# A change to a kernel

A Trainium2 kernel in Tile. Each change is traced through the code before it is run; then its result is given, and at the end why.

## The inputs

From the reference program:

~~~python
D_MODEL = 1024
BATCH = 1
SEQ = 512
DEPTH = 1
CHUNK = 64
EPS = 1e-6
POOL_WINDOWS = (2, 4, 8, 16)
POOL_WIDTH = D_MODEL
POOL_GROUP = POOL_WIDTH // len(POOL_WINDOWS)
LRU_WIDTH = D_MODEL
LRU_BLOCKS = 16
LRU_BLOCK = LRU_WIDTH // LRU_BLOCKS
CONV_WIDTH = 4
LRU_C = 8.0
SB_HEADS = 8
SB_HEAD_DIM = 128
SB_WIDTH = SB_HEADS * SB_HEAD_DIM
Q_BLOCK = 128
N_BRANCH = 3
IN_COLS = POOL_WIDTH + LRU_WIDTH + 3 * SB_WIDTH + N_BRANCH * D_MODEL
D_FF = ((8 * D_MODEL + 3 * 256 - 1) // (3 * 256)) * 256
kernel_name = "hybrid_pool_rglru_stickbreak_block"
_drawn_inputs = setup_inputs
def setup_inputs(seed: int = 0) -> dict:
    key = jax.random.key(seed)
    ks = jax.random.split(key, 24)
    f32 = jnp.float32
    nrm = lambda k, shape, s: jax.random.normal(k, shape, f32) * s
    u = jax.random.uniform(ks[13], (DEPTH, LRU_WIDTH), f32, minval=0.9, maxval=0.999)
    p = u ** (1.0 / LRU_C)
    lru_lambda = jnp.log(p) - jnp.log1p(-p)
    return {
        "x": nrm(ks[0], (BATCH, SEQ, D_MODEL), 1.0),
        "norm_mix": 1.0 + nrm(ks[1], (DEPTH, D_MODEL), 0.02),
        "w_in": nrm(ks[2], (DEPTH, D_MODEL, IN_COLS), D_MODEL ** -0.5),
        "b_gate": nrm(ks[3], (DEPTH, N_BRANCH * D_MODEL), 0.01),
        "w_pool": nrm(ks[4], (DEPTH, len(POOL_WINDOWS), POOL_GROUP, POOL_GROUP), POOL_GROUP ** -0.5),
        "pool_scale": 1.0 + nrm(ks[5], (DEPTH, POOL_WIDTH), 0.1),
        "conv_w": nrm(ks[6], (DEPTH, CONV_WIDTH, LRU_WIDTH), CONV_WIDTH ** -0.5),
        "conv_b": nrm(ks[7], (DEPTH, LRU_WIDTH), 0.01),
        "w_rg": nrm(ks[8], (DEPTH, LRU_BLOCKS, LRU_BLOCK, LRU_BLOCK), LRU_BLOCK ** -0.5),
        "b_rg": nrm(ks[9], (DEPTH, LRU_WIDTH), 0.01),
        "w_ig": nrm(ks[10], (DEPTH, LRU_BLOCKS, LRU_BLOCK, LRU_BLOCK), LRU_BLOCK ** -0.5),
        "b_ig": nrm(ks[11], (DEPTH, LRU_WIDTH), 0.01),
        "lru_lambda": lru_lambda,
        "q_norm": 1.0 + nrm(ks[14], (DEPTH, SB_HEAD_DIM), 0.02),
        "k_norm": 1.0 + nrm(ks[15], (DEPTH, SB_HEAD_DIM), 0.02),
        "w_branch": nrm(ks[16], (DEPTH, N_BRANCH, D_MODEL, D_MODEL), D_MODEL ** -0.5),
        "w_out": nrm(ks[17], (DEPTH, D_MODEL, D_MODEL), D_MODEL ** -0.5),
        "norm_ffn": 1.0 + nrm(ks[18], (DEPTH, D_MODEL), 0.02),
        "w_ffn_gate": nrm(ks[19], (DEPTH, D_MODEL, D_FF), D_MODEL ** -0.5),
        "w_ffn_up": nrm(ks[20], (DEPTH, D_MODEL, D_FF), D_MODEL ** -0.5),
        "w_ffn_down": nrm(ks[21], (DEPTH, D_FF, D_MODEL), D_FF ** -0.5),
    }
def setup_inputs(seed=0):
    import zlib
    import numpy as np
    out = dict(_drawn_inputs(seed))
    spreads = {}
    factors = {'norm_mix': 3.849,
     'b_gate': 8.0,
     'b_rg': 56.405,
     'b_ig': 48.043,
     'q_norm': 8.0,
     'k_norm': 8.0,
     'norm_ffn': 4.571,
     'conv_b': 6.204}
    for name, (base, spread) in spreads.items():
        noise = np.random.default_rng([zlib.crc32(name.encode()), seed]).standard_normal(out[name].shape)
        drawn = base * np.exp(spread * noise) if base else spread * noise
        out[name] = __import__('jax').numpy.asarray(drawn.astype(out[name].dtype))
    for name, factor in factors.items():
        out[name] = (out[name] * factor).astype(out[name].dtype)
    return out
~~~

## The kernel

This version passes the check below. Parts that the changes do not touch are left out, as marked.

~~~python
from contextlib import ExitStack
import concourse.bass as bass
import concourse.tile as tile
from concourse import mybir
from concourse.masks import make_identity
from concourse._compat import with_exitstack
F32 = mybir.dt.float32
F32R = mybir.dt.float32r
BF16 = mybir.dt.bfloat16
AF = mybir.ActivationFunctionType
ALU = mybir.AluOpType
AX = mybir.AxisListType
PSUM = bass.MemoryType.PSUM
P = 128
S = 512
D = 1024
KT = D // P
NS = S // P
DFF = 2816
NF = DFF // P
EPS = 1e-6
# ... lines 22 to 24 left out
VEC_SIZES = [
    ("norm_mix", 8), ("b_gate", 24), ("pool_scale", 8), ("conv_w", 32), ("conv_b", 8),
    ("b_rg", 8), ("b_ig", 8), ("lru_lambda", 8), ("q_norm", 1), ("k_norm", 1), ("norm_ffn", 8),
]
VOFF = {}
_o = 0
for _n, _s in VEC_SIZES:
    VOFF[_n] = _o
    _o += _s
NV = _o
ZSEG = {3: (0, 512), 0: (512, 128), 2: (640, 384), 1: (1024, 256)}
ZW = 1280
WTSEG = {0: (0, 0, 4), 1: (512, 1, 3), 3: (896, 2, 2), 2: (1152, 2, 2)}
WTW = 1408
@with_exitstack
def layer_kernel(ctx: ExitStack, tc: tile.TileContext, x, xt, vecs, w_in, w_pool, w_rg, w_ig,
                 w_branch, w_out, w_fg, w_fu, w_fd, out):
    nc = tc.nc
    act = nc.scalar.activation
    dve = nc.vector
    cst = ctx.enter_context(tc.tile_pool(name="cst", bufs=1))
    wp = ctx.enter_context(tc.tile_pool(name="wp", bufs=3))
    mp = ctx.enter_context(tc.tile_pool(name="mp", bufs=8))
    specs = []
    def cols(ap, k0, nk, c0, nc_):
        return ap[k0 * P:(k0 + nk) * P, c0:c0 + nc_].rearrange("(k p) c -> p k c", p=P)
    def add_chunk256(key, ap, c0):
        specs.append((key + (0,), cols(ap, 0, 4, c0, 256), 4, 256))
        specs.append((key + (1,), cols(ap, 4, 4, c0, 256), 4, 256))
    def add_qkv(g):
        for t in range(3):
            add_chunk256(("qkv", g, t), w_in, 2048 + t * 1024 + g * 256)
    def add_gate(br, c):
# ... lines 58 to 68 stand in the diff
        add_gate(1, c)
        add_branch(1, c)
    add_qkv(1)
    for c in range(2, 4):
        add_gate(1, c)
# ... lines 74 to 83 stand in the diff
        add_chunk256(("fg", c), w_fg, c * 256)
        add_chunk256(("fu", c), w_fu, c * 256)
    for e in range(2):
        for k in range(NF // 2):
            specs.append((("fd", e, k), cols(w_fd, 2 * k, 2, e * 512, 512), 2, 512))
    ready = {}
    state = {"i": 0}
    def load_split(src, shape, name, hl_alloc, dma_only=False):
        raw = wp.tile(shape, F32, tag="raw", name="raw" + name)
        nc.sync.dma_start(raw, src)
        hi, lo = hl_alloc(name)
        def split():
            act(hi, raw, AF.Copy)
            dve.tensor_tensor(lo, raw, hi.bitcast(F32), ALU.subtract)
        if dma_only:
            return hi, lo, split
        split()
        return hi, lo
    def emit_next():
        i = state["i"]
        if i >= len(specs):
            return
        key, src, a, b = specs[i]
        state["i"] = i + 1
        ready[key] = load_split(src, [P, a, b], str(i), lambda n: (
            wp.tile([P, a, b], F32R, tag="whi", name="whi" + n),
            wp.tile([P, a, b], F32R, tag="wlo", name="wlo" + n)))
    def weights(*key):
        while key not in ready:
            emit_next()
        while len(ready) < 3 and state["i"] < len(specs):
            emit_next()
        return ready.pop(key)
    def mm3(ps, lh, ll, rh, rl, start, stop):
        nc.tensor.matmul(ps, lh, rh, start=start, stop=False)
        nc.tensor.matmul(ps, lh, rl, start=False, stop=False)
        nc.tensor.matmul(ps, ll, rh, start=False, stop=stop)
    vt = cst.tile([P, NV], F32, tag="vt", name="vt")
    nc.sync.dma_start(vt, vecs)
    def vcol(name, i=0):
        o = VOFF[name] + i
        return vt[:, o:o + 1]
    idn = cst.tile([P, P], F32, tag="idn", name="idn")
    make_identity(nc, idn)
    ones = cst.tile([P, P], F32, tag="ones", name="ones")
    nc.gpsimd.memset(ones, 1.0)
    def rsqrt(y, ms, n, sfx):
        t = cst.tile([P, n], F32, tag="rsq" + sfx, name="rsq" + sfx)
        act(t, ms, AF.Ln)
        act(t, t, AF.Exp, scale=-0.5)
        dve.tensor_tensor(y, t, t, ALU.mult)
        dve.tensor_tensor(y, y, ms, ALU.mult)
# ... lines 136 to 157 stand in the diff
            hl = slot_r(f"hl{k}")
            gcol = vcol("norm_mix", k)
# ... lines 160 to 170 stand in the diff
        make_identity(nc, idb)
        mask = cst.tile([P, P], BF16, tag="mask", name="mask")
        nc.gpsimd.memset(mask, 0.0)
        nc.gpsimd.affine_select(out=mask, in_=mask, compare_op=ALU.is_gt, fill=NEG, base=0,
                                pattern=[[-1, P]], channel_multiplier=1)
        invpos = cst.tile([P, 16], F32, tag="invpos", name="invpos")
        for i in range(16):
            nc.gpsimd.memset(invpos[:, i:i + 1], 1.0 / (i + 1))
        wth = ap1.tile([P, WTW], F32R, tag="wth", name="wth")
        wtl = ap1.tile([P, WTW], F32R, tag="wtl", name="wtl")
        zpad = slice(WTSEG[3][0], WTSEG[3][0] + P)
        nc.gpsimd.memset(wth[:, zpad].bitcast(F32), 0.0)
        nc.gpsimd.memset(wtl[:, zpad].bitcast(F32), 0.0)
        rx16 = cst.tile([P, 16], F32, tag="rx16", name="rx16")
        rx2 = cst.tile([P, 16], F32, tag="rx2", name="rx2")
# ... lines 186 to 200 stand in the diff
                dg = slot(f"dg{s}")
                dve.tensor_scalar(dg[:, 0:P], idn, rx[:, s:s + 1], None, ALU.mult)
                nc.tensor.matmul(ps[:, s * P:(s + 1) * P], ones, dg[:, 0:P], start=True, stop=True)
            dve.tensor_copy(rb, ps)
            for t in range(2):
                for j in range(2):
                    dve.tensor_copy(rx16.rearrange("p (t s j) -> p t s j", t=2, j=2)[:, t, :, j], rx)
            dve.tensor_tensor(rx2, rx16, rx16, ALU.mult)
            dve.tensor_scalar(rx2, rx2, 1.0 / HD, None, ALU.mult)
        qg = cst.tile([P, 1], F32, tag="qg", name="qg")
        dve.tensor_scalar(qg, vcol("q_norm"), QSCALE, None, ALU.mult)
        lam = vt[:, VOFF["lru_lambda"]:VOFF["lru_lambda"] + 8]
        lt = [cst.tile([P, 8], F32, tag=f"lt{i}", name=f"lt{i}") for i in range(5)]
        nlam, eb, ex, s2, acc = lt
        dve.tensor_scalar(nlam, lam, -1.0, None, ALU.mult)
        dve.tensor_tensor(ex, nlam, lam, ALU.min)
        nc.gpsimd.memset(eb, 2.718281828459045)
        nc.gpsimd.tensor_tensor(ex, eb, ex, ALU.pow)
        dve.tensor_scalar(s2, ex, 2.0, None, ALU.add)
        dve.reciprocal(s2, s2)
        dve.tensor_tensor(ex, ex, s2, ALU.mult)
        dve.tensor_tensor(s2, ex, ex, ALU.mult)
        dve.tensor_scalar(acc, s2, 1.0 / 17, 1.0 / 15, ALU.mult, ALU.add)
        for n in (13, 11, 9, 7, 5, 3, 1):
            dve.tensor_tensor(acc, acc, s2, ALU.mult)
            dve.tensor_scalar(acc, acc, 1.0 / n, None, ALU.add)
        dve.tensor_tensor(acc, acc, ex, ALU.mult)
        dve.tensor_scalar(nlam, nlam, 0.0, 0.5, ALU.max, ALU.mult)
        dve.tensor_tensor(acc, acc, nlam, ALU.add)
        cpos = cst.tile([P, 8], F32, tag="cpos", name="cpos")
# ... lines 231 to 254 stand in the diff
            for half in range(2):
                wh, wl = weights(*key, half)
                for h in range(2):
                    for s in (2 * h, 2 * h + 1):
                        ts_ = slice(s * P, (s + 1) * P)
                        for kk in range(4):
                            k = 4 * half + kk
                            mm3(pss[h][:, s % 2, :], ht[k][0][:, ts_], ht[k][1][:, ts_],
                                wh[:, kk, :], wl[:, kk, :], k == 0 and s % 2 == 0,
                                k == KT - 1 and s % 2 == 1)
                    tick(nticks)
            return pss
        ypool = []
        pool_p = {}
        pool_w = {}
        def load_pool_weights(h):
            raw = wp.tile([P, 4, 256], F32, tag="raw", name=f"rawp{h}")
            nc.sync.dma_start(raw, w_pool[2 * h:2 * h + 2].rearrange("g (k p) c -> p (g k) c", p=P))
            hi = ap1.tile([P, 4, 256], F32R, tag="lhr", name=f"wph{h}", bufs=1)
            lo = ap1.tile([P, 4, 256], F32R, tag="llr", name=f"wpl{h}", bufs=1)
# ... lines 275 to 291 stand in the diff
                dve.tensor_copy(nxt[:, 0:sh], prev[:, 0:sh])
                dve.tensor_tensor(nxt[:, sh:], prev[:, sh:], prev[:, 0:S - sh], ALU.add)
                prev = nxt
                sh *= 2
            dve.scalar_tensor_tensor(prev[:, 0:w - 1], prev[:, 0:w - 1], float(w),
                                     invpos[:, 0:w - 1], ALU.mult, ALU.mult)
            dve.scalar_tensor_tensor(u, prev, 1.0 / w, u, ALU.mult, ALU.subtract)
            ph = slot_r(f"ph{g}{j}")
            pl = slot_r(f"pl{g}{j}")
            act(ph, u, AF.Copy)
            dve.tensor_tensor(pl, u, ph.bitcast(F32), ALU.subtract)
            pool_p.setdefault(g, []).append((ph, pl))
        def pool_back(g, j):
            wh, wl = pool_w[g // 2]
            hl = pool_p[g]
            ps = paux.tile([P, S], F32, tag="aux", name=f"pps{g}{j}")
            for kk in range(2):
                k = 2 * (g % 2) + kk
                cs = slice(j * P, (j + 1) * P)
                mm3(ps, wh[:, k, cs], wl[:, k, cs], hl[kk][0], hl[kk][1], kk == 0, kk == 1)
            yh = slot_r(f"yph{g}{j}")
            yl = slot_r(f"ypl{g}{j}")
            sc = vcol("pool_scale", 2 * g + j)
# ... lines 315 to 333 stand in the diff
                gt = slot(f"gt{br}{c}{j}")
                dve.tensor_tensor(gt, pss[j], rb, ALU.mult)
# ... lines 336 to 351 stand in the diff
            nc.gpsimd.memset(raw, 0.0)
            bd = src.rearrange("(t two) i j -> two i t j", two=2)
            for two in range(2):
                q = slice(64 * two, 64 * two + 64)
                nc.sync.dma_start(raw[q, :, q], bd[two])
            hi = ap1.tile([P, 8, P], F32R, tag="lh" + nm, name="lh" + nm)
            lo = ap1.tile([P, 8, P], F32R, tag="ll" + nm, name="ll" + nm)
            act(hi, raw, AF.Copy)
            dve.tensor_tensor(lo, raw, hi.bitcast(F32), ALU.subtract)
# ... lines 361 to 366 stand in the diff
                dve.scalar_tensor_tensor(xc[:, d:], u[:, 0:S - d], vcol("conv_w", 8 * (3 - d) + ct),
                                         xc[:, d:], ALU.mult, ALU.add)
            xh = slot_r(f"xch{ct}")
            xl = slot_r(f"xcl{ct}")
            act(xh, xc, AF.Copy)
            dve.tensor_tensor(xl, xc, xh.bitcast(F32), ALU.subtract)
            lru[ct] = [xc, xh, xl]
        def lru_gates(ct):
            xc, xh, xl = lru[ct]
            res = []
            for (hi, lo), bn, nm in ((lw[0], "b_rg", "r"), (lw[1], "b_ig", "i")):
                ps = paux.tile([P, S], F32, tag="aux", name=f"lg{nm}{ct}")
                mm3(ps, hi[:, ct, :], lo[:, ct, :], xh, xl, True, True)
                t = slot(f"lt{nm}{ct}")
                act(t, ps, AF.Sigmoid, bias=vcol(bn, ct))
                res.append(t)
            r, ig = res
            dve.tensor_tensor(ig, ig, xc, ALU.mult)
            lru[ct] = [r, ig]
        def lru_tanh(cts):
            for ct in cts:
                t = slot(f"th{ct}")
                act(t, lru[ct][0], AF.Tanh, scale=cpos[:, ct:ct + 1])
                lru[ct].append(t)
        def lru_exp(cts):
            for ct in cts:
                r = lru[ct][0]
                act(r, r, AF.Exp, scale=cneg[:, ct:ct + 1])
        def lru_sqrt(cts):
            for ct in cts:
                s_ = slot(f"sq{ct}")
                act(s_, lru[ct][2], AF.Sqrt)
                lru[ct].append(s_)
        ylru = {}
        def lru_scan(ct):
            e, ix, t, s_ = lru.pop(ct)
            dve.scalar_tensor_tensor(t, e, 1.0, t, ALU.add, ALU.mult)
            dve.tensor_scalar(t, t, -1.0, 1.0, ALU.mult, ALU.add)
            dve.scalar_tensor_tensor(s_, t, 1.0, s_, ALU.add, ALU.mult)
            dve.tensor_tensor(s_, s_, ix, ALU.mult)
# ... lines 407 to 434 stand in the diff
            rs = ap1.tile([P, 16], F32, tag="ars", name=f"ars{g}", bufs=2)
            for t in range(2):
                pss = tok_chunk(("qkv", g, t), nticks)
                for h in range(2):
                    act(qk[:, t, 2 * h:2 * h + 2, :], pss[h], AF.Copy)
                    sq = slot(f"sq{g}{t}{h}")
                    act(sq, pss[h].rearrange("p a b -> p (a b)"), AF.Square)
                    dve.tensor_reduce(ssq[:, 8 * t + 4 * h:8 * t + 4 * h + 4],
                                      sq.rearrange("p (a b) -> p a b", b=HD), AX.X, ALU.add)
            dve.tensor_tensor(ssq, ssq, rx2, ALU.mult)
            dve.tensor_scalar(ssq, ssq, EPS, None, ALU.add)
            rsqrt(rs, ssq, 16, f"q{g}")
            dve.tensor_tensor(rs, rs, rx16, ALU.mult)
            pss = tok_chunk(("qkv", g, 2), nticks)
            v = []
            for h in range(2):
                vh = slot_r(f"v{g}{h}h")
                vl = slot_r(f"v{g}{h}l")
                for i in range(2):
                    rc = rx[:, 2 * h + i:2 * h + i + 1]
                    c = slice(256 * i, 256 * i + 256)
                    act(vh[:, c], pss[h][:, i, :], AF.Copy, scale=rc)
                    dve.scalar_tensor_tensor(vl[:, c], pss[h][:, i, :], rc, vh[:, c].bitcast(F32),
                                             ALU.mult, ALU.subtract)
                v.append((vh, vl))
            return qk, v, rs
        def head_tasks(g, j, qk, v, rs):
            h = 2 * g + j
            st = {}
            def scale():
                for t in range(2):
                    blk = qk[:, t, :, j * HD:(j + 1) * HD]
                    r = rs.rearrange("p (t s j) -> p t s j", t=2, j=2)[:, t, :, j:j + 1]
                    dve.tensor_tensor(blk, blk, r.to_broadcast([P, NS, HD]), ALU.mult)
            def trans():
                for t, gcol in ((0, qg), (1, vcol("k_norm"))):
                    pt = paux.tile([P, S], F32, tag="aux", name=f"pq{h}{t}")
                    for s in range(NS):
                        nc.tensor.transpose(pt[:, s * P:(s + 1) * P],
                                            qk[:, t, s, j * HD:(j + 1) * HD], idn)
                    a = slot_r(f"qkh{h}{t}")
                    b = slot_r(f"qkl{h}{t}")
                    act(a, pt, AF.Copy, scale=gcol)
                    dve.scalar_tensor_tensor(b, pt, gcol, a.bitcast(F32), ALU.mult, ALU.subtract)
                    st[t] = (a, b)
            def scores():
# ... lines 481 to 483 left out
                for i in (3, 0, 2, 1):
                    c0, n = ZSEG[i]
                    ii = slice(i * P, (i + 1) * P)
                    w = max(n, 256)
                    mm3(z[:, c0:c0 + w], qh[:, ii], ql[:, ii], kh[:, 0:w], kl[:, 0:w], True, False)
                    nc.tensor.matmul(z[:, c0 + n - P:c0 + n], idb, mask, start=False, stop=True)
                A = ap1.tile([P, ZW], F32, tag="A", name=f"A{h}", bufs=2)
                zz = z[:, 0:ZW]
                act(A, zz, AF.Abs)
                act(A, A, AF.Exp, scale=-1.0)
                act(A, A, AF.Ln, bias=1.0)
                dve.scalar_tensor_tensor(A, zz, 0.0, A, ALU.max, ALU.add)
                for c0, n in ZSEG.values():
                    seg = A[:, c0:c0 + n][:, ::-1]
                    dve.tensor_tensor_scan(seg, ones[:, 0:1].to_broadcast([P, n]), seg, 0.0,
                                           ALU.mult, ALU.add)
                dve.tensor_tensor(A, zz, A, ALU.subtract)
                st["A"] = A
            def expw():
                A = st["A"]
                act(A, A, AF.Exp)
            def wtrans():
                A = st["A"]
                for c0, blocks in ((0, [(i, 0) for i in range(4)]),
                                   (512, [(i, 1) for i in range(1, 4)]),
                                   (1024, [(3, 3), (2, 2), (3, 2)])):
                    pt = paux.tile([P, S], F32, tag="aux", name=f"pw{h}_{c0}")
                    for n, (i, k) in enumerate(blocks):
                        zc = ZSEG[i][0] + k * P
                        nc.tensor.transpose(pt[:, n * P:(n + 1) * P], A[:, zc:zc + P], idn)
                    n = len(blocks) * P
                    act(wth[:, c0:c0 + n], pt[:, 0:n], AF.Copy)
                    dve.tensor_tensor(wtl[:, c0:c0 + n], pt[:, 0:n], wth[:, c0:c0 + n].bitcast(F32),
                                      ALU.subtract)
            def yout():
                ps = paux.tile([P, S], F32, tag="aux", name=f"py{h}")
                for n, k in enumerate((0, 1, 2, 3)):
                    c0, q0, nq = WTSEG[k]
                    vh, vl = v[k // 2]
# ... lines 523 to 531 stand in the diff
            nop = lambda: None
            bg.extend([a[0], a[1], b[0], a[2], b[1], nop, nop, a[3], nop, a[4], b[2], a[5],
                       nop, nop, b[3], nop, b[4], nop, b[5]])
        def gate_branch(br, cs):
            for c in cs:
                gts = gate_evac(br, c, chan_chunk(("gate", br, c), ht, 1))
                merge(br, c, chan_chunk(("br", br, c), ylru_hl, 1), gts)
        queue_attention(0, *qkv_group(0, 1))
        ylru_hl = [split_hl(ylru.pop(ct), f"yl{ct}") for ct in range(KT)]
        gate_branch(1, (0, 1))
# ... lines 542 to 594 stand in the diff
                t = mp.tile([P, S], F32, tag="m", name=f"x1{s}{e}")
                dve.tensor_tensor(t, ps, xr, ALU.add)
                x1[s][e] = t
                xn = scratch(f"xn{s}{e}")
                act(xn, t, AF.Square, accum_out=ssq2[:, s, e:e + 1])
                x1n[s, e] = xn
            c = slice(s, s + 1)
            dve.tensor_tensor(ms2[:, c], ssq2[:, s, 0:1], ssq2[:, s, 1:2], ALU.add)
            dve.tensor_scalar(ms2[:, c], ms2[:, c], 1.0 / D, EPS, ALU.mult, ALU.add)
            rsqrt(rs2[:, c], ms2[:, c], 1, f"b{s}")
            for e in range(2):
                dve.tensor_scalar(x1n[s, e], x1[s][e], rs2[:, c], None, ALU.mult)
        def h2_half(hf):
            hs = slice(256 * hf, 256 * hf + 256)
            for kp in range(KT // 2):
                pt = pp.tile([P, 2, 256], F32, tag="mm", name=f"pt2_{hf}{kp}")
                for i in range(2):
                    k = 2 * kp + i
                    for s in (2 * hf, 2 * hf + 1):
                        nc.tensor.transpose(pt[:, i, (s % 2) * P:(s % 2 + 1) * P],
                                            x1n[s, k // 4][:, (k % 4) * P:(k % 4 + 1) * P], idn)
                for i in range(2):
                    k = 2 * kp + i
                    gcol = vcol("norm_ffn", k)
                    hh, hl = h2[k]
                    act(hh[:, hs], pt[:, i, :], AF.Copy, scale=gcol)
                    dve.scalar_tensor_tensor(hl[:, hs], pt[:, i, :], gcol, hh[:, hs].bitcast(F32),
                                             ALU.mult, ALU.subtract)
        for s in range(NS):
            out_proj(s)
# ... lines 625 to 631 stand in the diff
                    ts_ = slice(s * P, (s + 1) * P)
                    for kk in range(2):
                        k = 2 * kc + kk
                        mm3(pss[s], lhs[k][0][:, ts_], lhs[k][1][:, ts_], wh[:, kk, :], wl[:, kk, :],
                            k == 0, k == nk - 1)
            for s in range(NS):
                finish(e, s, pss[s])
        acts = []
# ... lines 640 to 646 stand in the diff
                    hs = slice(256 * hf, 256 * hf + 256) if split else slice(0, S)
                    for half in range(2):
                        if hf == 0:
                            ww[half] = weights(nm, c, half)
                        wh, wl = ww[half]
                        for j in range(2):
                            cs = slice(j * P, (j + 1) * P)
                            for kk in range(4):
                                k = 4 * half + kk
                                mm3(pss[nm][j][:, hs], wh[:, kk, cs], wl[:, kk, cs],
                                    h2[k][0][:, hs], h2[k][1][:, hs], k == 0, k == KT - 1)
                    if split and hf == 0:
                        h2_half(1)
            for j in range(2):
                sg = scratch(f"sg{c}{j}")
                act(sg, pss["fg"][j], AF.Silu)
                dve.tensor_tensor(sg, sg, pss["fu"][j], ALU.mult)
                h = slot_r(f"ah{c}{j}")
                l = slot_r(f"al{c}{j}")
                act(h, sg, AF.Copy)
                dve.tensor_tensor(l, sg, h.bitcast(F32), ALU.subtract)
                acts.append((h, l))
        def finish_out(e, s, ps):
            o = scratch(f"o{e}{s}")
            dve.tensor_tensor(o, ps, x1[s][e], ALU.add)
            nc.sync.dma_start(out[s * P:(s + 1) * P, e * 512:(e + 1) * 512], o)
        for e in range(2):
            tok_proj("fd", e, NF, acts, finish_out)
_INS = ["x", "xt", "vecs", "w_in", "w_pool", "w_rg", "w_ig", "w_branch", "w_out",
        "w_ffn_gate", "w_ffn_up", "w_ffn_down"]
def kernel(**inputs):
    import numpy as _np
# ... lines 679 to 683 left out
    lay = {n: inputs[n][0] for n in _INS if n not in ("xt", "vecs")}
    lay["xt"] = inputs["x"][0].T
    lay["vecs"] = _np.concatenate([inputs[n].reshape(-1, P) for n, _ in VEC_SIZES]).T
    arrays, args = {}, []
    for name in _INS:
        a = _np.ascontiguousarray(lay[name])
        arrays[f"in_{name}_dram"] = a
        args.append(nc.dram_tensor(f"in_{name}_dram", a.shape, _mybir.dt.from_np(a.dtype),
                                   kind="ExternalInput").ap())
    o = nc.dram_tensor("out_0_dram", (1, S, D), F32, kind="ExternalOutput").ap()
# ... lines 694 to 697 left out
~~~

## The check

Each version is built for the chip and then run in the instruction-level simulator with its race detector on. The run must end, and the outputs must be finite and agree with the reference within bounds. A version can fail by a data race, a semaphore race, a deadlock, NaN or inf, wrong values, a read of memory that it has not written, or a refusal by the build. The simulator fills memory that was never written with NaN and refuses most reads of bytes that still belong to an earlier tile. Tile gives a tile its slot at its first write; tiles of one tag take their slots in the order in which the code first writes them, while other ready work may be reordered; a deadlock over slots is found when the kernel is built.

## Change 1, to the kernel above

~~~diff
--- before.py
+++ after.py
@@ -58,11 +58,22 @@
         add_chunk256(("gate", br, c), w_in, 5120 + br * 1024 + c * 256)
     def add_branch(br, c):
         add_chunk256(("br", br, c), w_branch[br], c * 256)
-    for g in range(4):
+    def add_pool(g):
         add_chunk256(("pool", g), w_in, g * 256)
-    for c in range(4):
+    def add_lru(c):
         add_chunk256(("lru", c), w_in, 1024 + c * 256)
-        add_gate(0, c)
+    add_pool(0)
+    add_pool(1)
+    add_gate(0, 0)
+    add_pool(2)
+    add_gate(0, 1)
+    add_pool(3)
+    add_gate(0, 2)
+    add_lru(0)
+    add_branch(0, 0)
+    add_gate(0, 3)
+    for c in range(1, 4):
+        add_lru(c)
         add_branch(0, c)
     add_qkv(0)
     for c in range(2):
@@ -74,10 +85,9 @@
         add_branch(1, c)
     add_qkv(2)
     add_gate(2, 0)
-    add_gate(2, 1)
     add_qkv(3)
-    add_gate(2, 2)
-    add_gate(2, 3)
+    for c in range(1, 4):
+        add_gate(2, c)
     for c in range(4):
         add_branch(2, c)
     for c in range(NF // 2):
@@ -136,22 +146,55 @@
         dve.tensor_scalar(y, y, -0.5, 1.5, ALU.mult, ALU.add)
         dve.tensor_tensor(y, y, t, ALU.mult)
     merged = []
+    sp = ctx.enter_context(tc.tile_pool(name="sp", bufs=52))
+    pmm = ctx.enter_context(tc.tile_pool(name="pmm", bufs=3, space=PSUM))
+    def slot(name, dt=F32):
+        return sp.tile([P, S], dt, tag="s", name=name)
+    def slot_r(name):
+        return slot(name, F32R)
+    def split_hl(src, nm):
+        h = slot_r(nm + "h")
+        l = slot_r(nm + "l")
+        act(h, src, AF.Copy)
+        dve.tensor_tensor(l, src, h.bitcast(F32), ALU.subtract)
+        return h, l
+    bg = []
+    def tick(n=1):
+        for _ in range(n):
+            if bg:
+                bg.pop(0)()
+    def chan_chunk(key, rhs, nticks=0):
+        pss = [pmm.tile([P, S], F32, tag="mm", name="ps_" + "_".join(map(str, key)) + f"_{j}")
+               for j in range(2)]
+        for half in range(2):
+            wh, wl = weights(*key, half)
+            for j in range(2):
+                for kk in range(4):
+                    k = 4 * half + kk
+                    cs = slice(j * P, (j + 1) * P)
+                    mm3(pss[j], wh[:, kk, cs], wl[:, kk, cs], rhs[k][0], rhs[k][1],
+                        k == 0, k == KT - 1)
+                tick(nticks)
+        return pss
+    def merge(br, c, pss, gts):
+        for j in range(2):
+            if br == 0:
+                m = mp.tile([P, S], F32, tag="m", name=f"m{c}{j}")
+                dve.tensor_tensor(m, pss[j], gts[j], ALU.mult)
+                merged.append(m)
+            else:
+                m = merged[2 * c + j]
+                dve.tensor_tensor(gts[j], pss[j], gts[j], ALU.mult)
+                dve.tensor_tensor(m, m, gts[j], ALU.add)
     with ExitStack() as mix:
-        sp = mix.enter_context(tc.tile_pool(name="sp", bufs=52))
         ap1 = mix.enter_context(tc.tile_pool(name="ap1", bufs=1))
-        pmm = mix.enter_context(tc.tile_pool(name="pmm", bufs=3, space=PSUM))
         pz = mix.enter_context(tc.tile_pool(name="pz", bufs=1, space=PSUM))
         paux = mix.enter_context(tc.tile_pool(name="paux", bufs=2, space=PSUM))
-        def slot(name, dt=F32):
-            return sp.tile([P, S], dt, tag="s", name=name)
-        def slot_r(name):
-            return slot(name, F32R)
+        xta = ap1.tile([P, 4, S], F32, tag="qk", name="xta", bufs=1)
+        xtb = [ap1.tile([P, 2, S], F32, tag="A", name=f"xtb{i}", bufs=2) for i in range(2)]
+        xts = [xta[:, k, :] for k in range(4)] + [xtb[k // 2][:, k % 2, :] for k in range(4)]
         def load_xt(k):
-            t = slot(f"xt{k}")
-            nc.sync.dma_start(t, xt[k * P:(k + 1) * P, :])
-            return t
-        emit_next()
-        xts = [load_xt(k) for k in range(4)]
+            nc.sync.dma_start(xts[k], xt[k * P:(k + 1) * P, :])
         ht = []
         def make_h(k):
             hh = slot_r(f"hh{k}")
@@ -160,11 +203,13 @@
             act(hh, xts[k], AF.Copy, scale=gcol)
             dve.scalar_tensor_tensor(hl, xts[k], gcol, hh.bitcast(F32), ALU.mult, ALU.subtract)
             ht.append((hh, hl))
+        emit_next()
         for k in range(4):
+            load_xt(k)
             make_h(k)
         emit_next()
-        xts += [load_xt(k) for k in range(4, KT)]
         for k in range(4, KT):
+            load_xt(k)
             make_h(k)
         emit_next()
         idb = cst.tile([P, P], BF16, tag="idb", name="idb")
@@ -186,15 +231,14 @@
         rx = cst.tile([P, NS], F32, tag="rx", name="rx")
         rb = ap1.tile([P, S], F32, tag="rb", name="rb")
         def input_rms():
-            ssq = cst.tile([P, NS, 2], F32, tag="ssqa", name="ssqa")
+            ssq = cst.tile([P, NS], F32, tag="ssqa", name="ssqa")
             ms = cst.tile([P, NS], F32, tag="msa", name="msa")
-            for s in range(NS):
-                for j in range(2):
-                    t = slot(f"x{s}{j}")
-                    nc.sync.dma_start(t, x[s * P:(s + 1) * P, j * 512:(j + 1) * 512])
-                    act(t, t, AF.Square, accum_out=ssq[:, s, j:j + 1])
-            dve.tensor_tensor(ms, ssq[:, :, 0], ssq[:, :, 1], ALU.add)
-            dve.tensor_scalar(ms, ms, 1.0 / D, EPS, ALU.mult, ALU.add)
+            xa = ap1.tile([P, 2, D], F32, tag="qk", name="xa", bufs=1)
+            xb = [ap1.tile([P, D], F32, tag="A", name=f"xb{i}", bufs=2) for i in range(2)]
+            for s, t in enumerate([xa[:, 0, :], xa[:, 1, :], xb[0], xb[1]]):
+                nc.sync.dma_start(t, x[s * P:(s + 1) * P, :])
+                act(t, t, AF.Square, accum_out=ssq[:, s:s + 1])
+            dve.tensor_scalar(ms, ssq, 1.0 / D, EPS, ALU.mult, ALU.add)
             rsqrt(rx, ms, NS, "a")
             ps = paux.tile([P, S], F32, tag="aux", name="rbps")
             for s in range(NS):
@@ -231,24 +275,6 @@
         cneg = cst.tile([P, 8], F32, tag="cneg", name="cneg")
         dve.tensor_scalar(cpos, acc, 8.0, None, ALU.mult)
         dve.tensor_scalar(cneg, acc, -16.0, None, ALU.mult)
-        bg = []
-        def tick(n=1):
-            for _ in range(n):
-                if bg:
-                    bg.pop(0)()
-        def chan_chunk(key, rhs, nticks=0):
-            pss = [pmm.tile([P, S], F32, tag="mm", name="ps_" + "_".join(map(str, key)) + f"_{j}")
-                   for j in range(2)]
-            for half in range(2):
-                wh, wl = weights(*key, half)
-                for j in range(2):
-                    for kk in range(4):
-                        k = 4 * half + kk
-                        cs = slice(j * P, (j + 1) * P)
-                        mm3(pss[j], wh[:, kk, cs], wl[:, kk, cs], rhs[k][0], rhs[k][1],
-                            k == 0, k == KT - 1)
-                    tick(nticks)
-            return pss
         def tok_chunk(key, nticks=0):
             pss = [pmm.tile([P, 2, 256], F32, tag="mm", name="ps_" + "_".join(map(str, key)) + f"_{j}")
                    for j in range(2)]
@@ -275,17 +301,13 @@
             act(hi, raw, AF.Copy)
             dve.tensor_tensor(lo, raw, hi.bitcast(F32), ALU.subtract)
             pool_w[h] = (hi, lo)
-        def evac_u(ps, name, early=False):
+        def evac_u(ps, name):
             u = slot(name)
-            if early:
-                act(u, ps, AF.Copy)
-                return u
-            dve.tensor_tensor(u, ps, rb, ALU.mult)
+            act(u, ps, AF.Copy)
             return u
-        def pool_mean(g, j, u, early):
+        def pool_mean(g, j, u):
             w = 2 << g
-            if early:
-                dve.tensor_tensor(u, u, rb, ALU.mult)
+            dve.tensor_tensor(u, u, rb, ALU.mult)
             prev, sh = u, 1
             while sh < w:
                 nxt = slot(f"pw{g}{j}{sh}")
@@ -315,19 +337,13 @@
             act(yh, ps, AF.Copy, scale=sc)
             dve.scalar_tensor_tensor(yl, ps, sc, yh.bitcast(F32), ALU.mult, ALU.subtract)
             ypool.append((yh, yl))
-        for g in range(4):
-            early = g < 2
+        def pool_chunk(g):
             pss = chan_chunk(("pool", g), ht, 1)
-            us = [evac_u(pss[j], f"up{g}{j}", early) for j in range(2)]
-            if g == 0:
-                load_pool_weights(0)
-                input_rms()
-            if g == 2:
-                load_pool_weights(1)
+            us = [evac_u(pss[j], f"up{g}{j}") for j in range(2)]
             for j in range(2):
-                bg.append(lambda g=g, j=j, u=us[j], early=early: pool_mean(g, j, u, early))
+                bg.append(lambda j=j, u=us[j]: pool_mean(g, j, u))
             for j in range(2):
-                bg.append(lambda g=g, j=j: pool_back(g, j))
+                bg.append(lambda j=j: pool_back(g, j))
         def gate_evac(br, c, pss):
             gts = []
             for j in range(2):
@@ -336,16 +352,6 @@
                 act(gt, gt, AF.Sigmoid, bias=vcol("b_gate", 8 * br + 2 * c + j))
                 gts.append(gt)
             return gts
-        def merge(br, c, pss, gts):
-            for j in range(2):
-                if br == 0:
-                    m = mp.tile([P, S], F32, tag="m", name=f"m{c}{j}")
-                    dve.tensor_tensor(m, pss[j], gts[j], ALU.mult)
-                    merged.append(m)
-                else:
-                    m = merged[2 * c + j]
-                    dve.tensor_tensor(gts[j], pss[j], gts[j], ALU.mult)
-                    dve.tensor_tensor(m, m, gts[j], ALU.add)
         lw = []
         for nm, src in (("r", w_rg), ("i", w_ig)):
             raw = wp.tile([P, 8, P], F32, tag="raw", name="rawl" + nm)
@@ -361,6 +367,7 @@
             lw.append((hi, lo))
         lru = {}
         def lru_conv(ct, u):
+            dve.tensor_tensor(u, u, rb, ALU.mult)
             xc = slot(f"xc{ct}")
             dve.tensor_scalar(xc, u, vcol("conv_w", 24 + ct), vcol("conv_b", ct), ALU.mult, ALU.add)
             for d in range(1, 4):
@@ -407,28 +414,41 @@
             h = slot(f"h{ct}")
             dve.tensor_tensor_scan(h, t, s_, 0.0, ALU.mult, ALU.add)
             ylru[ct] = h
-        def split_hl(src, nm):
-            h = slot_r(nm + "h")
-            l = slot_r(nm + "l")
-            act(h, src, AF.Copy)
-            dve.tensor_tensor(l, src, h.bitcast(F32), ALU.subtract)
-            return h, l
-        for c in range(4):
+        def lru_chunk(c):
             pss = chan_chunk(("lru", c), ht, 1)
             for j in range(2):
                 u = evac_u(pss[j], f"lu{c}{j}")
                 bg.append(lambda ct=2 * c + j, u=u: lru_conv(ct, u))
             for j in range(2):
                 bg.append(lambda ct=2 * c + j: lru_gates(ct))
-            if c % 2 == 1:
-                cts = list(range(2 * c - 2, 2 * c + 2))
-                for f in (lru_tanh, lru_exp, lru_sqrt):
-                    bg.append(lambda f=f, cts=cts: f(cts))
-                for ct in cts:
-                    bg.append(lambda ct=ct: lru_scan(ct))
-            gts = gate_evac(0, c, chan_chunk(("gate", 0, c), ht, 1))
-            merge(0, c, chan_chunk(("br", 0, c), ypool, 1), gts)
+            cts = (2 * c, 2 * c + 1)
+            for f in (lru_tanh, lru_exp, lru_sqrt):
+                bg.append(lambda f=f: f(cts))
+            for ct in cts:
+                bg.append(lambda ct=ct: lru_scan(ct))
+        g0 = {}
+        def gate0(c):
+            g0[c] = gate_evac(0, c, chan_chunk(("gate", 0, c), ht, 1))
+        def branch0(c):
+            merge(0, c, chan_chunk(("br", 0, c), ypool, 1), g0.pop(c))
+        pool_chunk(0)
+        load_pool_weights(0)
+        input_rms()
+        pool_chunk(1)
+        gate0(0)
+        bg.append(lambda: load_pool_weights(1))
+        pool_chunk(2)
+        gate0(1)
+        pool_chunk(3)
+        gate0(2)
+        lru_chunk(0)
+        branch0(0)
+        gate0(3)
+        for c in range(1, 4):
+            lru_chunk(c)
+            branch0(c)
         ysb = {}
+        ysb_hl = {}
         def qkv_group(g, nticks):
             qk = ap1.tile([P, 2, NS, 256], F32, tag="qk", name=f"qk{g}", bufs=1)
             ssq = ap1.tile([P, 16], F32, tag="assq", name=f"assq{g}", bufs=2)
@@ -523,9 +543,12 @@
                     vs = slice((k % 2) * 256 + j * HD, (k % 2) * 256 + (j + 1) * HD)
                     ws = slice(c0, c0 + nq * P)
                     mm3(ps[:, q0 * P:], vh[:, vs], vl[:, vs], wth[:, ws], wtl[:, ws], n == 0, n == 3)
-                y = slot(f"ysb{h}")
-                dve.tensor_copy(y, ps)
-                ysb[h] = y
+                if g < 2:
+                    y = slot(f"ysb{h}")
+                    dve.tensor_copy(y, ps)
+                    ysb[h] = y
+                else:
+                    ysb_hl[h] = split_hl(ps, f"ys{h}")
             return scale, trans, scores, expw, wtrans, yout
         def queue_attention(g, *qkv):
             a, b = head_tasks(g, 0, *qkv), head_tasks(g, 1, *qkv)
@@ -542,53 +565,49 @@
         queue_attention(1, *qkv_group(1, 1))
         gate_branch(1, (2, 3))
         queue_attention(2, *qkv_group(2, 1))
-        g2 = [gate_evac(2, c, chan_chunk(("gate", 2, c), ht, 1)) for c in range(2)]
+        def gate2(c, n=1):
+            return gate_evac(2, c, chan_chunk(("gate", 2, c), ht, n))
+        g2 = [gate2(0)]
         queue_attention(3, *qkv_group(3, 1))
-        g2 += [gate_evac(2, c, chan_chunk(("gate", 2, c), ht, 3)) for c in range(2, 4)]
+        for h in range(4):
+            bg.append(lambda h=h: ysb_hl.update({h: split_hl(ysb.pop(h), f"ys{h}")}))
+        g2 += [gate2(1), gate2(2, 2), gate2(3, 3)]
         tick(len(bg))
-        ysb_hl = [split_hl(ysb.pop(h), f"ys{h}") for h in range(KT)]
-        for c in range(4):
-            merge(2, c, chan_chunk(("br", 2, c), ysb_hl), g2[c])
+    mt = []
+    wo = {}
+    def load_out(e):
+        for kp in range(4):
+            raw = wp.tile([P, 2, 512], F32, tag="raw", name=f"rawo{e}{kp}")
+            nc.sync.dma_start(raw, cols(w_out, 2 * kp, 2, e * 512, 512))
+            for i in range(2):
+                wo[e, 2 * kp + i] = split_hl(raw[:, i, :], f"wo{e}{kp}{i}")
+    for c in range(4):
+        merge(2, c, chan_chunk(("br", 2, c), ysb_hl), g2[c])
+        for j in range(2):
+            mt.append(split_hl(merged[2 * c + j], f"mt{c}{j}"))
+        if c == 1:
+            load_out(0)
+    load_out(1)
     with ExitStack() as ffn:
-        sp = ffn.enter_context(tc.tile_pool(name="fp", bufs=65))
+        hp = ffn.enter_context(tc.tile_pool(name="hp", bufs=16))
         tp = ffn.enter_context(tc.tile_pool(name="tp", bufs=6))
-        pp = ffn.enter_context(tc.tile_pool(name="pp", bufs=8, space=PSUM))
-        def slot_r(name):
-            return sp.tile([P, S], F32R, tag="s", name=name)
+        pp = ffn.enter_context(tc.tile_pool(name="pp", bufs=5, space=PSUM))
         def scratch(name):
             return tp.tile([P, S], F32, tag="t", name=name)
-        def slot(name):
-            return sp.tile([P, S], F32, tag="s", name=name)
-        mt = []
-        for c in range(KT):
-            h = slot_r(f"mth{c}")
-            l = slot_r(f"mtl{c}")
-            act(h, merged[c], AF.Copy)
-            dve.tensor_tensor(l, merged[c], h.bitcast(F32), ALU.subtract)
-            mt.append((h, l))
-        wo = {}
-        for e in range(2):
-            for kp in range(4):
-                raw = wp.tile([P, 2, 512], F32, tag="raw", name=f"rawo{e}{kp}")
-                nc.sync.dma_start(raw, cols(w_out, 2 * kp, 2, e * 512, 512))
-                for i in range(2):
-                    h = slot_r(f"woh{e}{kp}{i}")
-                    l = slot_r(f"wol{e}{kp}{i}")
-                    act(h, raw[:, i, :], AF.Copy)
-                    dve.tensor_tensor(l, raw[:, i, :], h.bitcast(F32), ALU.subtract)
-                    wo[e, 2 * kp + i] = (h, l)
+        def h2_tile(name):
+            return hp.tile([P, S], F32R, tag="h", name=name)
         x1 = [[None, None] for _ in range(NS)]
         ssq2 = cst.tile([P, NS, 2], F32, tag="ssqb", name="ssqb")
         ms2 = cst.tile([P, NS], F32, tag="msb", name="msb")
         rs2 = cst.tile([P, NS], F32, tag="rsb", name="rsb")
-        h2 = [(slot_r(f"h2h{k}"), slot_r(f"h2l{k}")) for k in range(KT)]
+        h2 = [(h2_tile(f"h2h{k}"), h2_tile(f"h2l{k}")) for k in range(KT)]
         x1n = {}
         def out_proj(s):
             ts_ = slice(s * P, (s + 1) * P)
             for e in range(2):
                 xr = scratch(f"xr{s}{e}")
                 nc.sync.dma_start(xr, x[ts_, e * 512:(e + 1) * 512])
-                ps = pp.tile([P, S], F32, tag="mm", name=f"po{s}{e}")
+                ps = pmm.tile([P, S], F32, tag="mm", name=f"po{s}{e}")
                 for k in range(KT):
                     wh, wl = wo[e, k]
                     mm3(ps, mt[k][0][:, ts_], mt[k][1][:, ts_], wh, wl, k == 0, k == KT - 1)
@@ -625,7 +644,8 @@
             if s == 2:
                 h2_half(0)
         def tok_proj(key, e, nk, lhs, finish):
-            pss = [pp.tile([P, S], F32, tag="mm", name=f"po_{key}{e}{s}") for s in range(NS)]
+            pss = [(pmm if e == 1 and s < 3 else pp).tile([P, S], F32, tag="mm", name=f"po_{key}{e}{s}")
+                   for s in range(NS)]
             for kc in range(nk // 2):
                 wh, wl = weights(key, e, kc)
                 for s in range(NS):
@@ -640,7 +660,8 @@
         for c in range(NF // 2):
             pss = {}
             for nm in ("fg", "fu"):
-                pss[nm] = [pp.tile([P, S], F32, tag="mm", name=f"p{nm}{c}{j}") for j in range(2)]
+                pss[nm] = [(pmm if nm == "fg" else pp).tile([P, S], F32, tag="mm", name=f"p{nm}{c}{j}")
+                           for j in range(2)]
                 split = c == 0 and nm == "fg"
                 ww = {}
                 for hf in range(2 if split else 1):
~~~

### Trace

1. The hunks in order.
- Specs: new interleaving of `pool`, `gate 0`, `lru` and `br 0`; `gate 2` chunk 1 moves behind `qkv 3`.
- `sp` (52 slots, tag `s`) and `pmm` (3 banks) move out to `ctx`; `split_hl`, `tick`, `chan_chunk` and `merge` move up.
- `xt` and `x` stage in tags `qk` and `A` of `ap1`; `ssqa` becomes `[P, NS]`.
- `evac_u` always copies by `act`; `pool_mean` and `lru_conv` multiply by `rb`.
- The pool loop becomes `pool_chunk(g)`, called later; `load_pool_weights(1)` goes through `bg`.
- The `lw` loop stays where it was.
- `lru_chunk`, `gate0` and `branch0` are defined, then called in a new order.
- `yout` splits straight from PSUM for `g >= 2`; the other four heads are split through `bg`.
- `mt` and `wo` are built between `mix` and `ffn`, in `sp`.
- FFN: `hp` 16, `tp` 6, `pp` 5 banks, with `pmm` shared.

2. Does consumption follow the specs? Specs: pool0, pool1, gate00, pool2, gate01, pool3, gate02, lru0, br00, gate03, lru1, br01, lru2, br02, lru3, br03. Calls: `pool_chunk(0)`, `pool_chunk(1)`, `gate0(0)`, `pool_chunk(2)`, `gate0(1)`, `pool_chunk(3)`, `gate0(2)`, `lru_chunk(0)`, `branch0(0)`, `gate0(3)`, then lru and branch for 1 to 3. They are the same. Later: qkv2, gate20, qkv3, gate21 to gate23, br20 to br23, again equal. `ready` holds three before each pop, so `whi` and `wlo` (3 slots each) are enough for weights taken in order.

3. Sizes of the reused tags. `xta` is 4*512*4 = 8192 bytes, as is `qk{g}` (2*4*256*4); `xa` is 2*1024*4 = 8192. `xtb` and `xb` are 4096 each, under `A` at 5120. No tag of `ap1` grows, and during `mix` the same pools are open. In the FFN, `hp` + `tp` is 22*2048 = 45056 bytes. `ap1` had 5632*2 + 2048 + 8192 + 10240 + 4*4096 = 48128 before its small tiles, so the FFN peak is below that of `mix`. PSUM there is 3 + 5 = 8 banks.

4. Who frees `xta` before `xa` is written? The readers are the `act` and `dve` pairs of `make_h(0..3)`, which depend only on `vt` and the loads. `xtb` likewise is freed by `make_h(4..7)`. `ssq[:, s:s + 1]` takes one column per row block, and one [P, 1024] square covers all of D, so dropping the add of two halves leaves the same sum.

5. Which code now runs before the first pool work? In the old text `for g in range(4):` with `load_pool_weights(0)` and `load_pool_weights(1)` stood ahead of `lw = []`. In the new text only `def pool_chunk(g)` stands there. The loop `for nm, src in (("r", w_rg), ("i", w_ig)):` has the indentation of the `mix` body, inside no function, so it runs at once. `pool_chunk(0)` and `load_pool_weights(0)` come after the definitions of `lru_chunk`, `gate0` and `branch0`, hence after the `lw` loop.

6. Do these two loads share anything? In the `lw` loop: `hi = ap1.tile([P, 8, P], F32R, tag="lh" + nm, ...)` and `lo = ... tag="ll" + nm`. For `nm = "r"` the tags are `lhr` and `llr`, with the pool default `bufs=1`. In `load_pool_weights`: `hi = ap1.tile([P, 4, 256], F32R, tag="lhr", name=f"wph{h}", bufs=1)` and `lo = ... tag="llr" ... bufs=1`. There is one slot per tag, both tiles 4096 bytes. First writes in code order were wph0, wph1, lhr(lw); they are now lhr(lw), wph0, wph1.

7. What frees the slot for wph0? The readers of the `lw[0]` pair are in `lru_gates(ct)`: `mm3(ps, hi[:, ct, :], lo[:, ct, :], xh, xl, True, True)`, for ct = 0 to 7. The tile is released only after ct = 7. The `act(hi, raw, AF.Copy)` that first writes wph0 must wait for that.

8. Does `lru_gates(7)` depend on wph0, or can the scheduler run it first? Take the first trip: `pool_back(0, 0)` reads `wh, wl = pool_w[0]`, so it waits for wph0 and wpl0, and with it `ypool` stays empty. Other ready work may overtake it, for instance pool and gate chunks, and perhaps lru0, so far as slots allow. Middle: `branch0(0)` runs `chan_chunk(("br", 0, 0), ypool, 1)`, whose first matmuls use `ypool[0]`. It cannot start, so its two weight halves keep their slots in `whi` and `wlo`. Last: `lru_gates(7)` needs `lru_conv(7)`, hence `u` from `chan_chunk(("lru", 3), ...)`. The lru3 weights stand in tag order behind br00 (2 halves), gate03 (2), lru1 (2), br01 (2), lru2 (2) and br02 (2). br00 holds two of the three slots, and br01 then holds its own halves as well, since it too reads `ypool`. The lru3 weights can never all be loaded.

9. The cycle is: wph0's first write → release of the `lw` "r" tile → `lru_gates(7)` → lru3 matmuls → slots of `whi`/`wlo` → br00 and br01 matmuls → `ypool` → `pool_back(0, 0)` → wph0. A second cycle lies in `paux`, 2 banks of tag `aux`: the `pps` tiles of `pool_back` are first written before the `lg` tiles of `lru_gates`, so those cannot take banks ahead of a `pps` tile that waits for wph0. No reordering of ready work breaks either one.

10. Why did the old order not close this? There the `lw` "r" tile waited for wph1, whose readers `pool_back(2, j)` and `pool_back(3, j)` need nothing from `lw`. Even with some of them still in `bg` while the `lw` loop was traced, the chain ended.

11. Remaining places, briefly. `g0[c]` is filled before every `g0.pop(c)`. Is `ysb_hl` complete before branch 2? `tick(len(bg))` drains the list inside `mix`; keys 0 to 3 come from `update`, 4 to 7 from `yout`. `yout` of heads 4 to 7 splits `ps` with ScalarE and VectorE reads of PSUM into SBUF, which both engines may do. In the FFN, `h2_half(1)` takes `pp` banks while `fg` chunk 0 holds two of `pmm`, and `fd` for e = 0 takes four of five `pp` banks after `fu` is read; e = 1 takes three of `pmm` and the fifth of `pp`. Nothing there blocks.

12. Weighing: the staging, weight order and FFN banks close. The moved pool calls put the long-lived `lw` "r" pair ahead of wph0 in the single slots `lhr` and `llr`, and the wait is circular on every schedule. The expected first failure is a slot deadlock, found when the kernel is built.

Verdict before the run: it deadlocks (chance of passing: 3 in 100).

### Result

The version deadlocked.

~~~text
DeadlockException: Deadlock detected!
Tile wph0_299 (needed by I-301, InstActivation from kernel.py::301) is waiting for a slot of tag 'lhr' of pool 'ap1' (bufs=1); all of that tag's slots are held by lhr_225.
Tile ps_gate_0_0_1_453 (needed by I-485, InstMatmult from kernel.py::128) is waiting for a slot of tag 'mm' of pool 'pmm' (bufs=3); all of that tag's slots are held by ps_gate_0_0_0_452, ps_pool_1_0_344, ps_pool_1_1_345.
Tile whi7_512 (needed by I-514, InstActivation from kernel.py::106) is waiting for a slot of tag 'whi' of pool 'wp' (bufs=3); all of that tag's slots are held by whi4_348, whi5_398, whi6_456.
Tile rawp1_588 (needed by I-589, InstDMACopy from kernel.py::298) is waiting for a slot of tag 'raw' of pool 'wp' (bufs=3); all of that tag's slots are held by raw7_510, raw8_570, rawp0_297.
If the tiles on a line above must be live at the same time, raise bufs= for their tag or give some of them another tag.
  line 715, in kernel: with _tile.TileContext(nc) as tc:
~~~

## Trying a fix

Steps 5 to 9 found this: `wph0_299` waits for the sole `lhr` slot of `ap1`, held by `lhr_225`. A repair must write the lru pair after `wph1`'s last reader is traced; separate tags would cost 8192 bytes per partition, so the load is deferred until just before `lru_chunk(0)`.

~~~diff
--- before.py
+++ after.py
@@ -354,5 +354,5 @@
             return gts
         lw = []
-        for nm, src in (("r", w_rg), ("i", w_ig)):
+        def load_lru_weights(nm, src):
             raw = wp.tile([P, 8, P], F32, tag="raw", name="rawl" + nm)
             nc.gpsimd.memset(raw, 0.0)
@@ -442,4 +442,6 @@
         pool_chunk(3)
         gate0(2)
+        load_lru_weights("r", w_rg)
+        load_lru_weights("i", w_ig)
         lru_chunk(0)
         branch0(0)
~~~

`gate0(2)` runs the last `pool_back(3, 1)`, so the new order wph0, wph1, lru pair waits only on earlier work. The first `lru_gates` is popped in `branch0(0)`, when both entries of `lw` exist. No space is added. The `sp` count peaks near 49 of 52 before attention. The risk is a later fault that the early deadlock hid, in attention or in the FFN. Chance of passing: 87 in 100.

The patched version passed the check.

The run confirms that the slot deadlock is gone and that no later fault appears in attention or the FFN; the patched version was not run on a chip. The patch cures the fault for the check: it restores the order wph0, wph1, lru pair and keeps the moved chunks. It gives up an early load of the lru gate weights. The estimate of 49 `sp` slots was not measured. The try's "must write the lru pair after `wph1`'s last reader is traced" asks too much: it is enough that the pair's first write comes after that of `wph1` in code order. The kernel before change 1 wrote the pair while `pool_back(3, j)` was still in `bg`, as step 10 allows, and it passed.

## Why change 1 failed

A tile of a tag with `bufs=1` must have its last reader depend on nothing that needs the next tile of that tag. This follows from Tile's rule that the tiles of one tag are first written in code order. Before the change the pool loop, with both calls of `load_pool_weights`, stood above the `lw` loop, so the pool pairs took `lhr` and `llr` first, and their readers needed nothing from `lw`. After the change the lru pair is written first and is held until `lru_gates(7)`, which cannot run before `pool_back(0, 0)` has read `wph0`.

On a chip. The build stops while the instructions are being ordered, so no program exists and nothing reaches a chip.

The trace in hindsight. The forecast of a slot deadlock was right. Steps 5 to 7 decided it, and they hold.

Step 8 is false in "br00 holds two of the three slots". By the specs, the weight tiles 4, 5 and 6 that hold `whi` are gate00's two halves and pool2's first. "br01 then holds its own halves as well" is false too, as that would make four tiles in three slots. "perhaps lru0" can overtake is also false: the stop comes at the second bank of gate00. The two pool1 banks are still held there, because `up10` of tag `s` is first written after `yph00` in code order, and `yph00` waits for `wph0`.

Step 9's first cycle, through "br00 and br01 matmuls", is therefore not the one reached. Its second, through `paux`, holds by code order, though the message does not name `aux`.

To carry over. When loops become functions called later, check code left at the old place that shares a tag with them: list the tag's first writes in the new order, and see whether any use of a tile that holds a slot depends on a later tile that waits for that slot. With `bufs=1` that is already the next tile.
